# A change to a kernel

A Trainium2 kernel in raw Bass. Each change is traced through the code before it is run; then its result is given, and at the end why.

## The inputs

From the reference program:

~~~python
D_MODEL = 2048
BATCH = 1
SEQ = 256
DEPTH = 2
GRID_W = 64
CTX_LEN = 256
D_MLSTM = D_MODEL // 2
N_MLSTM_HEADS = 4
MLSTM_HEAD_DIM = D_MLSTM // N_MLSTM_HEADS
MLSTM_CHUNK = 64
QK_CONV = 3
N_DIR = 2
D_POOL = D_MODEL - D_MLSTM
POOL_WINDOWS = (2, 4, 8, 16)
N_POOL_GROUPS = len(POOL_WINDOWS)
POOL_GROUP_DIM = D_POOL // N_POOL_GROUPS
N_GATE = 2 * N_DIR * N_MLSTM_HEADS
N_IN_EVEN = 5 * D_MLSTM + N_GATE + 2 * D_POOL
EVEN_SPLITS = (D_MLSTM, 2 * D_MLSTM, 3 * D_MLSTM, 4 * D_MLSTM, 5 * D_MLSTM,
               5 * D_MLSTM + N_GATE, 5 * D_MLSTM + N_GATE + D_POOL)
D_SGU = D_MODEL
N_SGU_HEADS = 8
SGU_HEAD_DIM = D_SGU // N_SGU_HEADS
SGU_CHUNK = 128
N_IN_ODD = 3 * D_SGU
N_EVEN = (DEPTH + 1) // 2
N_ODD = DEPTH // 2
DEEPNORM_ALPHA = (2.0 * DEPTH) ** 0.25
DEEPNORM_BETA = (8.0 * DEPTH) ** -0.25
LN_EPS = 1e-5
DEPTH_2 = 1
PLE_DIM = 256
RMS_EPS = 1e-6
N_HEADS = 16
QK_NOPE_DIM = 128
QK_ROPE_DIM = 64
V_HEAD_DIM = 128
QK_HEAD_DIM = QK_NOPE_DIM + QK_ROPE_DIM
def setup_inputs(seed=0):
    out = dict(first_inputs(seed))
    for name, value in second_inputs(seed + 1).items():
        if name != "x":
            out[name + "_2"] = value
    return out
def setup_inputs(seed=0):
    import zlib
    import numpy as np
    out = dict(_drawn_inputs(seed))
    spreads = {}
    factors = {'ctx': 2.855,
     'conv_qk': 2.719,
     'b_igate': 64.0,
     'mh_norm_g': 5.963,
     'pool_scale': 4.221,
     'sgu_ln_g': 4.774,
     'sgu_ln_b': 7.933,
     'b_sp': 3.501,
     'b_gate_2': 8.0,
     'q_norm_2': 4.816,
     'kv_norm_2': 3.941,
     'b_rg_a_2': 64.0,
     'b_rg_x_2': 64.0,
     'ple_norm_2': 26.025,
     'conv_b_2': 5.63,
     'ffn_norm_2': 2.923}
    for name, (base, spread) in spreads.items():
        noise = np.random.default_rng([zlib.crc32(name.encode()), seed]).standard_normal(out[name].shape)
        drawn = base * np.exp(spread * noise) if base else spread * noise
        out[name] = __import__('jax').numpy.asarray(drawn.astype(out[name].dtype))
    for name, factor in factors.items():
        out[name] = (out[name] * factor).astype(out[name].dtype)
    return out
~~~

## The kernel

This version passes the check below. Parts that the changes do not touch are left out, as marked.

~~~python
from contextlib import ExitStack
import numpy as np
import concourse.bass as bass
from concourse import mybir
F32 = mybir.dt.float32
F32R = mybir.dt.float32r
U32 = mybir.dt.uint32
F16 = mybir.dt.float16
ALU = mybir.AluOpType
ACT = mybir.ActivationFunctionType
AX = mybir.AxisListType.X
P = 128
T = 256
D = 2048
KC = D // P
RING = 4
UNIT = 2048
NBUF = 4
HALF = UNIT // 2
TILES = 4
NH = 4
ALPHA = 4.0 ** 0.25
LN_EPS = 1e-5
# ... lines 24 to 31 left out
TG = 8
GR = 4
# ... lines 34 to 107 left out
        s.u0, s.n0, s.p0, s.t0, s.td, s.ta = u, n, p, t, td, ta
        s.npi, s.ppi = pattern.count("N"), pattern.count("P")
# ... lines 110 to 123 left out
PLAN, N_UNITS, N_SPLIT = plan()
# ... lines 125 to 130 left out
def program(nc, A, out):
    with ExitStack() as ctx:
# ... lines 133 to 141 left out
        hb = [fixed(f"unit_hi{i}", [P, HALF], F32R) for i in range(NBUF)]
        lb = [fixed(f"unit_lo{i}", [P, HALF], F32R) for i in range(NBUF)]
# ... lines 144 to 156 left out
        def zone(name, kb, shape, dt=F32):
            off = z0 + int(kb * KB)
            assert off + int(np.prod(shape[1:])) * 4 <= nc.sbuf_usable_end, (name, off)
            return place(name, shape, dt, off)
        bank = [ctx.enter_context(nc.psum_tensor(f"bank{i}", [P, 512], F32)) for i in range(8)]
        sems = {}
        def S(name):
            if name not in sems:
                sems[name] = ctx.enter_context(nc.semaphore(name))
            return sems[name]
        slot_loaded = [S(f"slot_loaded{i}") for i in range(RING)]
        hi_done, lo_done, half_done = S("hi_done"), S("lo_done"), S("half_done")
        plain_done = S("plain_done")
        tile_free = {"D": S("tile_free_dve"), "A": S("tile_free_act")}
        def V(name, i=0, n=1):
            return vec[:, VOFF[name] + i:VOFF[name] + i + n]
# ... lines 173 to 175 left out
        ident, ones = C("ident"), C("ones")
        def bc(ap, n):
            return ap.unsqueeze(1).to_broadcast([ap.shape[0], n, ap.shape[1]])
        def flat(ap):
            return ap.rearrange("p a b -> p (a b)")
        xl = [zone("xl_hi", 0, [P, KC, T], F32R), zone("xl_lo", 16, [P, KC, T], F32R)]
# ... lines 182 to 185 left out
        vv = zone("v0", 82, [P, 4, NH, 257])
        qq = zone("q0", 98.0625, [P, 8, T])
        vst = zone("vstage", 66, [P, 4, 2, T])
        gi = zone("gate_i", 98, [64, 512])
        gf = zone("gate_f", 100, [64, 512])
        gt = zone("gate_t", 102, [64, 512])
# ... lines 192 to 210 stand in the diff
        ch = zone("cond_parts", 110, [P, KC, 4], F32R)
        acc = zone("ada_acc", 110.25, [P, D])
        acc3 = zone("ada_acc3", 66, [P, D])
        acc4 = zone("ada_acc4", 98, [P, D])
        acc5 = zone("ada_acc5", 32, [P, D])
        accs = {"out0": acc3, "v1": acc4, "z1": acc5}
# ... lines 217 to 250 left out
        W = zone("peer_w", 32, [P, I2, T])
# ... lines 252 to 285 left out
        def _(sp):
            sp.dma_start(cond[:], A["cond"]).then_inc(S("cond_in"), 16)
            def release(s, pos, it):
                if s.pattern[pos] == "N":
                    n = s.n0 + s.pattern[:pos].count("N")
                    sp.wait_ge(lo_done, 2 * (n + it * s.npi) + 2)
                else:
                    p = s.p0 + s.pattern[:pos].count("P")
                    sp.wait_ge(plain_done, p + it * s.ppi + 1)
# ... lines 295 to 316 left out
            for g in range(NG):
                sp.wait_ge(S("final"), g + 1)
                sp.dma_start(out[:, g * GR:(g + 1) * GR, :], h[:, g * GR:(g + 1) * GR, :]).then_inc(S("out_done"), 16)
            sp.wait_ge(S("out_done"), 16 * NG)
        def iterations(eng, s, body, mid=None, peel=0):
# ... lines 322 to 333 left out
        def _(pool):
# ... lines 335 to 342 left out
            pool.wait_ge(lo_done, 2 * NFIRST)
            for s in ORDER[1:]:
                if s.npi:
                    def body(it, last):
                        for j in range(s.npi):
# ... lines 348 to 351 left out
                            for f in range(2):
                                b = (2 * (s.n0 + j) + f) % NBUF
                                pool.wait_ge(hi_done, 2 * n + f + 1)
                                pool.tensor_tensor(lb[b][:], ring[slot][:, f * HALF:(f + 1) * HALF],
                                                   hb[b][:].bitcast(F32), ALU.subtract).then_inc(lo_done, 1)
# ... lines 357 to 364 left out
        def _(pe):
# ... lines 366 to 372 left out
            def n_unit(s, movs, per_tile, it, j):
                n_tiles = s.tiles // len(movs)
                n = s.n0 + j + it * s.npi
                for f in range(2):
                    b = (2 * (s.n0 + j) + f) % NBUF
                    pe.wait_ge(lo_done, 2 * n + f + 1)
                    for i in range(8 * f, min(8 * f + 8, n_tiles * per_tile)):
# ... lines 380 to 383 left out
                        if k == 0:
                            pe.wait_ge(tile_free[s.eng], s.base + tile[-1] + 1 + it * (s.npi * s.tiles))
                        for w, x in ((hb, 0), (hb, 1), (lb, 0)):
                            for m, mv in enumerate(movs):
                                mm = pe.matmul(bank[(s.t0 + tile[m]) % TILES][:, 0:T],
                                               w[b][:, (i % 8) * P:(i % 8 + 1) * P], mv[x][:, k, :],
                                               start=(k == 0 and w is hb and x == 0),
                                               stop=(k == per_tile - 1 and w is lb))
                    mm.then_inc(half_done, 1)
            def ada_sum(b):
                name, n = (("v", 8), ("k", 16), ("up", 4), ("out0", 8), ("v1", 8), ("z1", 8))[b]
                pe.wait_ge(plain_done, PLAN[name].p0 + n)
                a = accs.get(name, acc)
                for c in range(KC):
# ... lines 398 to 408 stand in the diff
                    for pos, kind in enumerate(s.pattern):
                        if kind == "P":
                            continue
                        n_unit(s, movs, per_tile, it, j)
                        if extra is not None:
                            extra(it, j)
                        j += 1
                iterations(pe, s, body, mid, 1 if name in SPLITS else 0)
# ... lines 417 to 421 left out
            def feature_sum(src, dst, ready, value, done):
                n = src.shape[1]
                for k in range(n):
                    if k % GR == 0 and (k == 0 or n == KC):
                        pe.wait_ge(S(ready), value + k // GR)
                    mm = pe.matmul(dst, ones, src[:, k, :], start=(k == 0), stop=(k == n - 1))
                mm.then_inc(S(done), 1)
            def acc_sum(dst, value, done):
                pe.wait_ge(S("h_acc"), value)
                pe.matmul(dst, ones, hacc[:], start=True, stop=True).then_inc(S(done), 1)
            def ada_unit(n, g, i):
                b = i // 4
                rows = bank[4 + b]
                if i % 4 == 0 and g:
                    pe.wait_ge(S("ada_rows"), 2 * (g - 1) + b + 1)
                for f in range(2):
                    u = (2 * n + f) % NBUF
                    pe.wait_ge(lo_done, 2 * n + f + 1)
# ... lines 440 to 445 left out
                    mm.then_inc(half_done, 1)
# ... lines 447 to 456 left out
            def both_sets(dst, w, b, i, mvs, k, first, last):
                for w_, x in ((w[0], 0), (w[0], 1), (w[1], 0)):
                    for m, mv in enumerate(mvs):
                        mm = pe.matmul(dst[:, m * T:(m + 1) * T], w_[b][:, (i % 8) * P:(i % 8 + 1) * P], mv[x][:, k, :],
                                       start=(first and w_ is w[0] and x == 0 and m == 0), stop=(last and w_ is w[1]),
                                       skip_group_check=True)
# ... lines 463 to 465 left out
            for n, (kind, g, i) in enumerate(FIRST):
# ... lines 467 to 473 left out
                for f in range(2):
                    b = (2 * n + f) % NBUF
                    pe.wait_ge(lo_done, 2 * n + f + 1)
# ... lines 477 to 479 left out
                    mm.then_inc(half_done, 1)
            n = PLAN["gates"].n0
            for f in range(2):
                b = (2 * n + f) % NBUF
                pe.wait_ge(lo_done, 2 * n + f + 1)
                for i in range(8 * f, 8 * f + 8):
                    mm = both_sets(bank[7], (hb, lb), b, i, (xl, xc), i, i == 0, i == KC - 1)
                mm.then_inc(half_done, 1)
            sv = PLAN["v"]
            def v_transposes(i):
                if i < 4:
                    pe.wait_ge(S("v_lead"), 2 * (i + 1))
                else:
                    pe.wait_ge(tile_free["D"], TILES + sv.td + 2 * (i - 3))
# ... lines 494 to 503 left out
            for d in range(2):
                for t in range(4):
                    mm = pe.matmul(bank[5][:, (d * 4 + t) * 4:(d * 4 + t) * 4 + 4],
                                   gi[:, t * P:(t + 1) * P], ident[0:64, 32 * d:32 * d + 4],
                                   start=True, stop=True, skip_group_check=True)
            mm.then_inc(S("gate_cols"), 1)
            run("k", [xl, xc], extra=lambda it, j: v_transposes(j + 5) if j < 3 else None)
            ada_sum(1)
            pe.wait_ge(S("rows_ready"), 1)
            for d in range(2):
                for t in range(2):
                    at_ = 32 + (d * 2 + t) * 4
                    mm = pe.matmul(bank[5][:, at_:at_ + 4], erow[:, t * P:(t + 1) * P],
# ... lines 517 to 524 stand in the diff
            pe.wait_ge(S("mod_ready"), NG + 1)
            for i in range(2 * NH):
                pick = ident[0:64, 32 * (i % 2) + i // 2:32 * (i % 2) + i // 2 + 1].to_broadcast([64, P])
                mm = pe.matmul(bank[4 + i // 2][:, (i % 2) * T:(i % 2 + 1) * T], pick, mrow[:], start=True, stop=True,
                               skip_group_check=True)
                if i % 2:
                    mm.then_inc(S("bc_done"), 1)
            w = slot_wait("poolw")
            pe.wait_ge(S("pooled"), 1)
            pe.wait_ge(tile_free["A"], TILES + PLAN["poolw"].ta)
            pe.wait_ge(tile_free["D"], TILES + PLAN["poolw"].td)
# ... lines 536 to 542 left out
            mm.then_inc(plain_done, 1)
            def scores(hd):
                if hd >= 1:
                    pe.wait_ge(S("probs_ready"), 2 * hd)
                for t in range(4):
                    for c in range(2):
                        mm = pe.matmul(bank[5 + t // 2][:, (t % 2) * T:(t % 2 + 1) * T],
                                       kk[:, 2 * hd + c, t * P:(t + 1) * P], qq[:, 2 * hd + c, :],
                                       start=(c == 0), stop=(c == 1), skip_group_check=True)
                mm.then_inc(S("scores_done"), 1)
            def prob_value(i):
                hd, d = i // 2, i % 2
                pe.wait_ge(S("probs_ready"), i + 1)
                if i >= 2:
                    pe.wait_ge(S("h_half") if d == 0 else S("h_tok"), hd)
                for c in range(2):
                    tiles = ([0, 1, 2], [0, 1, 2, 3])[c] if d == 0 else ([0, 1, 3, 2], [0, 1, 3])[c]
                    for n, t in enumerate(tiles):
                        mm = pe.matmul(bank[2 * (i % 2) + c][:, 0:257], pt[i % 2][:, t, c * P:(c + 1) * P], vv[:, t, hd, :],
# ... lines 562 to 600 stand in the diff
            run("v1", [xl])
            acc_sum(bank[5][:, 0:T], 2, "lnv_sum")
            feature_sum(sq1, bank[6][:, 0:T], "lnv_in", 1, "lnv_sum")
            run("u1", [xl], mid=(1, lambda: ada_sum(4)))
            pe.wait_ge(S("v1_norm"), NG)
# ... lines 606 to 653 left out
            def between_q(it, j):
                if 1 <= j <= 4:
                    for i in (2 * j - 2, 2 * j - 1):
                        pe.wait_ge(tile_free["D"], TILES + PLAN["uq"].td + i + 1)
# ... lines 658 to 662 left out
            pe.wait_ge(tile_free["D"], TILES + PLAN["ao"].td)
# ... lines 664 to 680 left out
            def att_values(hd):
# ... lines 682 to 686 left out
                pe.matmul(bank[5 + hd % 2][:, P:T], vt2[:, 1, hd * P:(hd + 1) * P], ptt[hd % 2][:, T:T + P],
                          start=False, stop=True, skip_group_check=True).then_inc(S("att_o"), 1)
# ... lines 689 to 700 left out
            pe.wait_ge(tile_free["D"], TILES + PLAN["rg"].td)
            for c in range(KC):
# ... lines 703 to 705 left out
                ma = pe.matmul(b[:, 0:T], wa[:, c * P:(c + 1) * P], xcv[:, c, :], start=True, stop=True,
                               skip_group_check=True)
                mx_ = pe.matmul(b[:, T:2 * T], wx[:, c * P:(c + 1) * P], xcv[:, c, :], start=True, stop=True,
                                skip_group_check=True)
# ... lines 710 to 722 left out
            pe.wait_ge(tile_free["D"], TILES + PLAN["sk"].td)
# ... lines 724 to 738 left out
            for r in range(2):
# ... lines 740 to 758 left out
                pe.wait_ge(tile_free["A"], TILES + s.ta)
                pe.wait_ge(S("g_used"), (r + 1) * (T // TG) + 2)
                def body(it, first, r=r, s=s):
                    for j in range(4):
                        n = s.n0 + j + it * 4
                        pe.wait_ge(S("wr_ready"), r * I2 + j + 1 + it * 4)
                        for f in range(2):
# ... lines 766 to 774 left out
                            mm.then_inc(half_done, 1)
# ... lines 776 to 784 left out
        def _(act):
            def hi(n, place):
                slot, loads, n_static = place
                act.wait_ge(slot_loaded[slot], 16 * loads)
                for f in range(2):
                    b = (2 * n_static + f) % NBUF
                    act.wait_ge(half_done, 2 * n + f + 1)
                    act.activation(hb[b][:], ring[slot][:, f * HALF:(f + 1) * HALF], ACT.Copy).then_inc(hi_done, 1)
            def ahead(s, j, it, last):
                L = len(s.pattern)
                n = s.n0 + j + 1 + it * s.npi
                if j + 1 < s.npi:
                    u = s.u0 + s.npos[j + 1]
                    hi(n, (u % RING, u // RING + 1 + it * (L // RING), s.n0 + j + 1))
                elif not last:
                    u = s.u0 + s.npos[0]
                    hi(n, (u % RING, u // RING + 1 + (it + 1) * (L // RING), s.n0 + s.npi))
                else:
                    u = first_n_after(s)
                    if u is not None :
                        hi(n, (u % RING, u // RING + 1, s.n0 + s.npi * s.iters))
            def by_group(dst, src, func, ready, before, done):
                for g in range(NG):
                    act.wait_ge(S(ready), before + g + 1)
                    act.activation(flat(dst[:, g * GR:(g + 1) * GR, :]), flat(src[:, g * GR:(g + 1) * GR, :]), func
                                   ).then_inc(S(done), 1)
            roots = [0]
            def root(ap):
                roots[0] += 1
                act.preload_act_table(ACT.Sqrt)
                act.wait_ge(S("var_ready"), roots[0])
                act.activation(ap, ap, ACT.Sqrt).then_inc(S("root_done"), 1)
            def run(name, evac=None, first=(), mid=None, table=None):
                s = PLAN[name]
                if table is not None:
                    act.preload_act_table(table)
                def body(it, last):
                    for j in range(s.npi):
                        ahead(s, j, it, last)
                        if evac is not None:
                            act.wait_ge(half_done, NBUF + 2 * (s.n0 + j + it * s.npi) + 2)
                            i = j + it * s.npi
                            evac(i, bank[(s.t0 + j) % TILES][:, 0:T]).then_inc(tile_free["A"], 1)
                        if first and isinstance(it, int) and it == 0 and j < len(first):
                            first[j]()
                iterations(act, s, body, mid, 1 if first else 0)
            def at_chunk(t, i):
                if isinstance(i, int):
                    return t[:, i, :]
                return t[:, bass.ds(i, 1), :].rearrange("p a t -> p (a t)")
            act.wait_ge(S("cond_in"), 16)
            act.activation(flat(cond[:]), flat(cond[:]), ACT.Silu).then_inc(S("cond_ready"), 1)
            act.wait_ge(S("cond_ready"), 1)
            act.activation(ch[:, :, 0:2], cond[:], ACT.Copy).then_inc(S("cond_ready"), 1)
            act.wait_ge(S("init"), 1)
            s0 = PLAN["first"]
            def ada_row(b):
                act.activation(arow[:, b, :], bank[4 + b][0:4, :], ACT.Copy).then_inc(S("ada_rows"), 1)
# ... lines 843 to 847 left out
            for n in range(NFIRST + 1):
                for g in range(NG):
                    for b in range(2):
                        end = FIRST.index(("A", g, 4 * b + 3))
                        if n == end + 2:
                            act.wait_ge(half_done, NBUF + 2 * end + 2)
# ... lines 854 to 866 left out
            act.activation(gw[:], gt[:], ACT.Exp, scale=-1.0).then_inc(S("gate_exp"), 1)
            run("v")
            act.wait_ge(S("gate_rows"), 2)
            act.activation(erow[:], erow[:], ACT.Exp, scale=-1.0).then_inc(S("rows_ready"), 1)
            def alpha_x(i):
                if i:
                    act.wait_ge(S("h1_ready"), 1)
                act.activation(flat(h[:]), flat(h[:]), ACT.Copy, scale=ALPHA).then_inc(S(f"ax{i}"), 1)
            run("k", first=(lambda: alpha_x(0),))
            run("q")
            act.wait_ge(tile_free["D"], TILES + PLAN["q"].td)
# ... lines 878 to 893 stand in the diff
                    act.wait_ge(S("num_done"), i - 1)
                for t in range(4):
                    ins = act.activation(pt[i % 2][:, t, :], mb[:, i, :], ACT.Exp, scale=-1.0,
                                         bias=acol[:, d, t, hd:hd + 1])
# ... lines 898 to 922 stand in the diff
            by_group(xl[0], tx, ACT.Copy, "xm1_tmp", 0, "xm1_hi")
            run("v1", first=(lambda: alpha_x(1),))
            by_group(sq1, vf, ACT.Square, "lnv_c", 0, "lnv_in")
            root(rstd[:])
            run("u1", lambda i, ps: act.activation(at_chunk(uu, i), ps, ACT.Copy))
            run("z1", lambda i, ps: act.activation(at_chunk(zz, i), ps, ACT.Silu), table=ACT.Silu)
            by_group(yh[0], uu, ACT.Copy, "y1", 0, "y1_hi")
            run("out1")
            by_group(sq0, h, ACT.Square, "ln1_c", 0, "ln1_in")
# ... lines 932 to 940 left out
            def c_square(i, a, b, dst):
                act.wait_ge(S("c_evac"), i)
                act.activation(flat(csq[:, dst:dst + b - a, :]), flat(cr[:, a:b, :]), ACT.Square).then_inc(S("csq"), 1)
            def c_hi(i, a, b, dst):
                act.wait_ge(S("c_norm"), i)
                act.activation(flat(cn[0][:, dst:dst + b - a, :]), flat(cr[:, a:b, :]), ACT.Copy).then_inc(S("cn_hi"), 1)
# ... lines 947 to 954 left out
            def o_hi(hd):
                act.wait_ge(S("att_o"), hd + 1)
                act.activation(oh[0][:, hd, :], bank[5 + hd % 2][:, 0:T], ACT.Copy).then_inc(S("o_hi"), 1)
# ... lines 958 to 970 left out
            act.activation(lam_s[:], lam_s[:], ACT.Exp, scale=-1.0).then_inc(S("lam_exp"), 1)
            for c in range(KC):
                if c < KC - 1:
                    act.wait_ge(S("rg_done"), c + 1)
                else:
                    act.wait_ge(plain_done, PLAN["rg"].p0 + 2)
                b = bank[5 + c % 2]
                act.activation(xr[:, c, :], b[:, 0:T], ACT.Sigmoid, bias=V("b_ra", c)).then_inc(S("rg_r"), 1)
                if c >= 2:
                    act.wait_ge(S("ix_used"), c - 1)
                act.activation(rw[:, c % 2, :], b[:, T:2 * T], ACT.Sigmoid, bias=V("b_rx", c)).then_inc(S("rg_used"), 1)
            def decay():
                act.wait_ge(S("la_ready"), 1)
                act.activation(flat(xr[:]), flat(la[:]), ACT.Exp).then_inc(S("a_ready"), 1)
            def tanh():
                act.wait_ge(S("a_ready"), 1)
                act.activation(flat(la[:]), flat(la[:]), ACT.Tanh).then_inc(S("a_ready"), 1)
            def mult_root():
                act.wait_ge(S("m2_ready"), 1)
                act.activation(flat(la[:]), flat(la[:]), ACT.Sqrt).then_inc(S("mult_ready"), 1)
# ... lines 991 to 996 left out
            run("yr", lambda i, ps: act.activation(at_chunk(yr, i), ps, ACT.Gelu_apprx_tanh),
                table=ACT.Gelu_apprx_tanh)
            act.wait_ge(S("scanned"), 1)
            run("gr", lambda i, ps: act.activation(at_chunk(xr, i), ps, ACT.Sigmoid, bias=gate_bias(16 + i)),
                table=ACT.Sigmoid)
# ... lines 1002 to 1007 left out
            def gate_exp():
                act.wait_ge(S("topk_done"), 1)
                act.activation(flat(bv[:].rearrange("p t h k -> p t (h k)")),
                               flat(bv[:].rearrange("p t h k -> p t (h k)")), ACT.Exp).then_inc(S("gate_e"), 1)
                act.preload_act_table(ACT.Gelu_apprx_tanh)
            for r in range(2):
# ... lines 1014 to 1016 left out
                def u_body(it, last, r=r, s=s):
                    for j in range(4):
                        ahead(s, j, it, last)
                        act.wait_ge(half_done, NBUF + 2 * (s.n0 + j + it * 4) + 2)
                        act.activation(at_chunk(W, j + it * 4), bank[(s.t0 + j) % TILES][:, 0:T],
                                       ACT.Gelu_apprx_tanh).then_inc(tile_free["A"], 1)
# ... lines 1023 to 1025 left out
                def v_body(it, last, r=r, s=s):
                    for j in range(4):
                        act.wait_ge(half_done, NBUF + 2 * (s.n0 + j + it * 4) - 2)
# ... lines 1029 to 1042 left out
        def _(dve):
            seq_sem = S("dve_seq")
            seq = [0, 0]
            def go(ins):
                seq[0] += 1
                return ins.then_inc(seq_sem, 1)
            def sync():
                dve.wait_ge(seq_sem, seq[1] + seq[0])
# ... lines 1051 to 1066 left out
            def ada(s, j, it):
# ... lines 1068 to 1089 left out
            def run(name, evac, per=0, after=None):
                s = PLAN[name]
                def body(it):
                    for j in range(s.npi):
                        ada(s, j, it)
                        for tl in range(s.tiles):
                            f = 1
                            if s.tiles > 2 or name == "uq":
                                f = ((tl + 1) * PER_TILE[name] - 1) // 8
                            if tl == 0 or s.tiles > 2 or name == "uq":
                                dve.wait_ge(half_done, NBUF + 2 * (s.n0 + j + it * s.npi) + f + 1)
                            i = j * s.tiles + tl + it * (s.npi * s.tiles)
                            evac(i, bank[(s.t0 + j * s.tiles + tl) % TILES][:, 0:T], j * s.tiles + tl
                                 ).then_inc(tile_free["D"], 1)
                        if after is not None and j in after:
                            after[j]()
                loop(s.iters, per, body)
# ... lines 1107 to 1159 left out
                dve.wait_ge(tile_free["D"], TILES + s.td + i)
# ... lines 1161 to 1163 left out
                dve.wait_ge(tile_free["D"], TILES + s.td + i)
# ... lines 1165 to 1167 left out
                dve.wait_ge(tile_free["D"], TILES + s.td + s.npi * s.iters * s.tiles)
                event("h_acc")
            def event(name):
                sync()
                dve.memset(tick[:], 0.0).then_inc(S(name), 1)
                dve.wait_ge(S(name), events.setdefault(name, 0) + 1)
                events[name] += 1
            events = {}
            for i, (sem_, n) in enumerate(((half_done, NBUF), (tile_free["D"], TILES), (tile_free["A"], TILES),
                                           (S("v_tok"), 1), (S("g_done"), 2), (S("g_used"), 2),
                                           (S("init"), 1))):
# ... lines 1179 to 1181 left out
            def modulated(g):
# ... lines 1183 to 1185 left out
                for b, first, one in ((0, 16, 1.0), (1, 0, 0.0)):
                    cols = bank[6][:, 16 * b:16 * b + 16].rearrange("p (c s) -> p c s", s=4)
# ... lines 1188 to 1219 left out
            dve.wait_ge(half_done, NBUF + 2 * s.n0 + 2)
            for m in range(2):
# ... lines 1222 to 1225 left out
                dve.tensor_copy(gf[:, a:a + T], ps[64:128, 0:T]).then_inc(tile_free["D"], 1)
            dve.wait_ge(tile_free["D"], TILES + 2)
# ... lines 1228 to 1235 left out
            def v_step(j):
                if j >= 1:
                    ada(sv, j, 0)
                dve.wait_ge(half_done, NBUF + 2 * (sv.n0 + j) + 2)
                for m in range(2):
                    dve.tensor_copy(vst[:, j, m, :], bank[(sv.t0 + 2 * j + m) % TILES][:, 0:T]
                                    ).then_inc(tile_free["D"], 1)
# ... lines 1243 to 1280 left out
            def k_body(it):
                for j in range(s.npi):
                    ada(s, j, it)
                    dve.wait_ge(half_done, NBUF + 2 * (s.n0 + j + it * s.npi) + 2)
                    for m in range(2):
                        conv3("conv_k", kk, it * s.npi + j, bank[(s.t0 + 2 * j + m) % TILES][:, 0:T], T - m * T
                              ).then_inc(tile_free["D"], 1)
# ... lines 1288 to 1297 left out
            dve.wait_ge(half_done, NBUF + 2 * PLAN["q"].n0)
            go(dve.memset(upad[:], 0.0)); sync()
            run("up", lambda i, ps, _: dve.tensor_copy(
                at(upad, i).rearrange("p (r c) -> p r c", r=4)[:, :, PAD:PAD + ROW],
                ps.rearrange("p (r c) -> p r c", r=4)))
            dve.wait_ge(tile_free["D"], TILES + PLAN["zp"].td)
# ... lines 1304 to 1311 left out
            for g in range(4):
# ... lines 1313 to 1319 left out
                go(dve.tensor_tensor(oth[:, :, 0:ROW], res[:, :, PAD:PAD + ROW],
                                     bc(C("invcnt", g * ROW, (g + 1) * ROW), 8), ALU.mult)); sync()
                go(dve.tensor_tensor(u[:, :, PAD:PAD + ROW], oth[:, :, 0:ROW], u[:, :, PAD:PAD + ROW], ALU.subtract))
                sync()
            event("pooled")
            dve.wait_ge(plain_done, PLAN["poolw"].p0 + 1)
            dve.wait_ge(tile_free["A"], TILES + PLAN["poolw"].ta)
# ... lines 1327 to 1333 stand in the diff
                nums = bank[2 * (i % 2)], bank[2 * (i % 2) + 1]
                dve.wait_ge(S("num_done"), i + 1)
                for c in range(2):
                    go(dve.scalar_tensor_tensor(dcol[:, d, c:c + 1], nums[c][:, T:T + 1], -1.0,
                                                ecol[:, d, c, hd:hd + 1], ALU.mult, ALU.max))
                sync()
                for c in range(2):
                    go(dve.tensor_tensor(dcol[:, d, c:c + 1], nums[c][:, T:T + 1], dcol[:, d, c:c + 1], ALU.max))
                sync()
                go(dve.reciprocal(dcol[:, d, :], dcol[:, d, :]))
                if d == 0:
                    event("den_f")
                    return
# ... lines 1347 to 1354 stand in the diff
                dve.wait_ge(S("gexp"), i + 1)
                a = pt[i % 2]
                for t, q in ((2, 0), (3, 1)):
                    go(dve.scalar_tensor_tensor(a[:, t, q * P:(q + 1) * P], a[:, t, q * P:(q + 1) * P], 1.0, tri[d],
                                                ALU.min, ALU.mult))
                sync()
                if d == 0:
                    dve.wait_ge(S("scores_done"), hd + 1)
                for b in range(2):
                    go(dve.scalar_tensor_tensor(a[:, 2 * b:2 * b + 2, :],
# ... lines 1365 to 1410 stand in the diff
                s = PLAN[name]
                acc_start()
                def evac(i, ps, _):
                    go(dve.scalar_tensor_tensor(at(h, i), ps, mcol(col + i, 0), at(h, i), ALU.mult, ALU.add)); sync()
# ... lines 1415 to 1418 left out
            residual("out0", 32)
# ... lines 1420 to 1449 left out
            dve.wait_ge(tile_free["A"], TILES + PLAN["z1"].ta)
            for c in range(KC):
                b_sp = slot_sp[:, HALF + (c // 2) * P:HALF + (c // 2 + 1) * P]
                dve.wait_ge(S("sgu_done"), c + 1)
                dve.tensor_tensor(vst1[:, c % 2, :].rearrange("p (n t) -> p n t", n=2),
                                  bank[4 + c % 4][:, 0:T].rearrange("p (n t) -> p n t", n=2), bc(b_sp, 2), ALU.add
                                  ).then_inc(S("sgu_read") if c < KC - 1 else plain_done, 1)
                if c < KC - 1:
                    dve.wait_ge(S("sgu_read"), c + 1)
                else:
                    dve.wait_ge(plain_done, PLAN["wsp"].p0 + 1)
# ... lines 1461 to 1464 left out
            for g in range(NG):
                for j in range(GR * g, GR * (g + 1)):
                    ada(s, j, 0)
                dve.wait_ge(tile_free["A"], TILES + PLAN["z1"].ta + GR * (g + 1))
# ... lines 1469 to 1488 left out
            def c_ready(n):
                dve.wait_ge(tile_free["D"], TILES + PLAN["cc"].td + n)
# ... lines 1491 to 1540 left out
            dve.wait_ge(tile_free["D"], TILES + PLAN["ao"].td)
# ... lines 1542 to 1580 left out
            def conv4(i, ps, _):
                x = at(xcv, i)
                go(dve.tensor_scalar(x, ps, vcol("conv_w", 48 + i), vcol("conv_b", i), ALU.mult, ALU.add)); sync()
                for j in (2, 1, 0):
                    ins = dve.scalar_tensor_tensor(at(xcv, i, 3 - j, T), ps[:, 0:T - 3 + j], vcol("conv_w", 16 * j + i),
# ... lines 1586 to 1604 left out
                    dve.wait_ge(tile_free["A"], TILES + PLAN["ga"].ta + c + 1)
# ... lines 1606 to 1620 left out
            dve.wait_ge(tile_free["A"], TILES + PLAN["gr"].ta)
# ... lines 1622 to 1625 left out
            dve.wait_ge(tile_free["A"], TILES + PLAN["ro"].ta)
# ... lines 1627 to 1630 left out
            dve.wait_ge(tile_free["D"], TILES + PLAN["wo"].td)
# ... lines 1632 to 1715 left out
            for r in range(2):
# ... lines 1717 to 1728 left out
                def gated(i, k, r=r):
                    dve.wait_ge(S("g_done"), r * groups + 3 + i)
                    w_ = W[:, :, bass.ds(i * TG, TG)]
                    dve.scalar_tensor_tensor(w_, bank[5 + k][:, :].rearrange("p (t i) -> p i t", t=TG), 1.0 / GATE_UP,
                                             w_, ALU.mult, ALU.mult).then_inc(S("g_used"), 1)
# ... lines 1734 to 1737 left out
                dve.wait_ge(tile_free["A"], TILES + PLAN[f"peer_v{r}"].ta)
# ... lines 1739 to 1757 left out
                dve.wait_ge(half_done, NBUF + 2 * (s.n0 + s.npi * s.iters))
# ... lines 1759 to 1769 left out
            dve.wait_ge(tile_free["A"], TILES + PLAN["pp"].ta)
# ... lines 1771 to 1780 left out
def units(w, per=1):
    k, n = w.shape
    a = w.reshape(k // P, P, n // P // per, per, P).transpose(2, 1, 3, 0, 4)
    return a.reshape(n // P // per, P, -1)
def feature_major(x):
    return np.ascontiguousarray(np.asarray(x).reshape(x.shape[0], -1, P).transpose(2, 1, 0))
def constants():
    c = {"ident": np.eye(P), "ones": np.ones((P, P)), "tri_u": np.triu(np.ones((P, P))),
         "tri_l": np.tril(np.ones((P, P))), "iota": np.tile(np.arange(P), (P, 1))}
# ... lines 1790 to 1807 left out
    return (np.concatenate([c[n] for n, _ in CON], 1).astype(np.float32),
            np.concatenate([c2[n] for n, _ in CON2], 1).astype(np.float32))
def layout(a):
    f = np.float32
    w = np.zeros((N_UNITS, P, UNIT), f)
    def put(name, ns, ps=None):
        s = PLAN[name]
        if ns is not None:
            at = [s.u0 + it * len(s.pattern) + p for it in range(s.iters) for p in s.npos]
            w[at[:len(ns)], :, :ns.shape[2]] = ns
        if ps is not None:
            at = [s.u0 + it * len(s.pattern) + p for it in range(s.iters)
                  for p, kind in enumerate(s.pattern) if kind == "P"]
            w[at, :, :ps.shape[2]] = ps
    ada = a["ada_w"].reshape(2, KC, P, 3, D).transpose(0, 3, 1, 2, 4).reshape(6, KC, P, D)
    we = a["w_in_even"][0]
# ... lines 1824 to 1826 left out
    for n, (kind, g, i) in enumerate(FIRST):
        if kind == "A":
            k = 4 * (i % 4)
            lead[n] = ada[1 - i // 4][k:k + 4, :, 512 * g:512 * (g + 1)].transpose(1, 0, 2).reshape(P, UNIT)
        else:
            lead[n] = vw[GR * g:GR * (g + 1)].transpose(1, 0, 2).reshape(P, UNIT)
    put("first", lead)
    g = np.zeros((D, P), f)
    gc = 5 * m
    for kind in range(2):
        for d in range(2):
            g[:, 64 * kind + 32 * d:64 * kind + 32 * d + 4] = we[:, gc + 8 * kind + 4 * d:gc + 8 * kind + 4 * d + 4]
# ... lines 1839 to 1849 stand in the diff
    put("z1", units(wo[:, 2 * D:]), ada[5, 8:16])
    sp = np.concatenate([a["w_sp"][0].transpose(2, 0, 1).reshape(P, -1),
                         np.broadcast_to(a["b_sp"][0].reshape(1, -1), (P, 8 * P))], 1)
    put("wsp", None, sp[None])
    put("out1", units(a["w_out_odd"][0]))
    wi = a["w_in_2"][0]
    kr = wi[:, 1280:1344]
    put("cc", units(np.concatenate([wi[:, 768:1280], kr, kr, wi[:, 0:768]], 1)))
# ... lines 1858 to 1909 left out
~~~

## The check

Each version is built for the chip and then run in the instruction-level simulator with its race detector on. The run must end, and the outputs must be finite and agree with the reference within bounds. A version can fail by a data race, a semaphore race, a deadlock, NaN or inf, wrong values, a read of memory that it has not written, or a refusal by the build. The simulator fills memory that was never written with NaN and refuses most reads of bytes that still belong to an earlier tile.

## Change 1, to the kernel above

~~~diff
--- before.py
+++ after.py
@@ -192,19 +192,19 @@
         gw = zone("gate_w", 104, [64, 512])
         gp = zone("gate_p", 106, [64, 512])
         gq = zone("gate_q", 108, [64, 512])
-        sigo = zone("sig_o", 32, [P, 8, T])
+        sigo = zone("sig_o", 32, [P, 2, NH, T])
         y0 = zone("y0", 40, [P, KC, T])
-        silm, silp = y0[:, 0:8, :], y0[:, 8:16, :]
+        silp, silm = y0[:, 0:8, :], y0[:, 8:16, :]
         upad = zone("u_pad", 56, [P, 8, 4 * ROWP])
         ps_ = [zone("pool_a", 106.0625, [P, 8, ROWP]), zone("pool_b", 108.5625, [P, 8, ROWP])]
-        pt = [zone("probs0", 0, [P, 4, T]), zone("probs1", 4, [P, 4, T])]
-        hs = zone("h_sum", 8, [P, 8, T])
-        mb = zone("m_rows", 16, [P, 2 * NH, T])
-        hk = [zone("h_tok0", 24, [P, 2, T]), zone("h_tok1", 26, [P, 2, T])]
-        ecol = zone("e_cols", 112, [P, 2, 2, NH])
-        dcol = zone("den_cols", 112.0625, [P, 2, 2])
-        hq = zone("h_sq", 28, [P, 2, T])
-        hr = zone("h_rstd", 108, [P, 4, T])
+        pt = [zone("probs0", 56, [P, 4, T]), zone("probs1", 60, [P, 4, T])]
+        hk = zone("h_tok", 8, [P, NH, 2, T])
+        mb = zone("m_rows", 106.0625, [P, 2 * NH, T])
+        ecol = zone("e_cols", 114.0625, [P, 2, 2, NH])
+        dcol = zone("den_cols", 114.125, [P, 2, 2])
+        bst = zone("h_stats", 114.1875, [P, 2, 6])
+        hmv = zone("h_mean_var", 114.25, [P, NH, 2, 2])
+        hvar = zone("h_rstd", 114.3125, [P, NH, 2])
         hacc = zone("h_acc", 116.25, [P, T])
         hsq = zone("h_square", 117.25, [P, T])
         arow = zone("ada_rows", 114, [4, 2, 512])
@@ -398,11 +398,28 @@
                     mm = pe.matmul(bank[4][:, 64 + b * KC + c:65 + b * KC + c], a[:, c * P:(c + 1) * P],
                                    ones[:, 0:1], start=True, stop=True, skip_group_check=True)
                 mm.then_inc(S("ada_sum"), 1)
-            def run(name, movs=None, per_tile=KC, extra=None, mid=None):
+            def o_tokens():
+                s = PLAN["o"]
+                pe.wait_ge(tile_free["D"], TILES + s.td)
+                for j in range(s.npi):
+                    n = s.n0 + j
+                    for f in range(2):
+                        u = (2 * n + f) % NBUF
+                        pe.wait_ge(lo_done, 2 * n + f + 1)
+                        for q in range(2):
+                            k = 4 * (j % 4) + 2 * f + q
+                            for w_, x in ((hb, 0), (hb, 1), (lb, 0)):
+                                for t in range(2):
+                                    mm = pe.matmul(bank[(s.t0 + 2 * (j // 4) + t) % TILES][:],
+                                                   xl[x][:, k, t * P:(t + 1) * P], w_[u][:, q * 512:(q + 1) * 512],
+                                                   start=(k == 0 and w_ is hb and x == 0),
+                                                   stop=(k == KC - 1 and w_ is lb))
+                        mm.then_inc(half_done, 1)
+            def run(name, movs=None, per_tile=KC, extra=None, mid=None, early=False):
                 s = PLAN[name]
                 if s.td:
                     pe.wait_ge(tile_free["D"], TILES + s.td)
-                if s.ta:
+                if s.ta and not early:
                     pe.wait_ge(tile_free["A"], TILES + s.ta)
                 def body(it, last):
                     j = 0
@@ -517,8 +534,8 @@
                                    ident[0:64, 32 * d:32 * d + 4], start=True, stop=True, skip_group_check=True)
             mm.then_inc(S("gate_cols"), 1)
             run("q", [xl])
-            run("o", [xl])
-            run("zm", [xl])
+            o_tokens()
+            run("zm", [xl], early=True)
             run("up", [xl])
             ada_sum(2)
             run("zp", [xl])
@@ -562,39 +579,34 @@
                                        start=(n == 0), stop=(n == len(tiles) - 1), skip_group_check=True)
                 mm.then_inc(S("num_done"), 1)
             def turn_head(g):
-                pe.wait_ge(S("h_tok"), g + 1)
+                pe.wait_ge(S("head_norm"), g + 1)
                 if g:
-                    pe.wait_ge(S("hn_in"), g)
+                    pe.wait_ge(S("head_y"), g)
                 for c in range(2):
                     for t in range(2):
-                        mm = pe.transpose(bank[4][:, c * T + t * P:c * T + (t + 1) * P], hk[g % 2][:, t, c * P:(c + 1) * P],
+                        mm = pe.transpose(bank[4][:, c * T + t * P:c * T + (t + 1) * P], hk[:, g, t, c * P:(c + 1) * P],
                                           ident)
                 mm.then_inc(S("h_turned"), 1)
-            def head_sum(g, r):
-                pe.wait_ge(S("hn_in") if r == 0 else S("hn_sq"), g + 1)
-                if r == 0 and g:
-                    pe.wait_ge(S("var_ready"), g)
-                for c in range(2):
-                    mm = pe.matmul(bank[7][:, r * T:(r + 1) * T], ones, hs[:, 2 * g + c, :] if r == 0 else hq[:, c, :],
-                                   start=(c == 0), stop=(c == 1), skip_group_check=True)
-                mm.then_inc(S("hn_sum"), 1)
             pe.wait_ge(S("qk_silu"), 2)
             pe.wait_ge(S("v_tok"), 8 + 1)
             pe.wait_ge(S("scan_in"), 2)
             pe.wait_ge(S("bc_kept"), NH)
             scores(0)
-            pe.wait_ge(S("yp_done"), 1)
-            for i in range(2 * NH + 3):
-                if i % 2 == 1 and i // 2 + 1 < NH:
-                    scores(i // 2 + 1)
-                if i < 2 * NH:
-                    prob_value(i)
-                if i >= 2 and i % 2 == 0 and (i - 2) // 2 < NH:
-                    turn_head((i - 2) // 2)
-                if i >= 3 and i % 2:
-                    head_sum((i - 3) // 2, 0)
-                if i >= 4 and i % 2 == 0:
-                    head_sum((i - 4) // 2, 1)
+            pe.wait_ge(S("y0"), 2)
+            prob_value(0)
+            scores(1)
+            prob_value(1)
+            prob_value(2)
+            scores(2)
+            prob_value(3)
+            prob_value(4)
+            prob_value(5)
+            scores(3)
+            prob_value(6)
+            turn_head(0)
+            prob_value(7)
+            for g in range(1, NH):
+                turn_head(g)
             run("out0", [xl], extra=lambda it, j: ada_sum(3) if j == 14 else None)
             acc_sum(bank[5][:, 0:T], 1, "ln0_sum")
             feature_sum(sq0, bank[6][:, 0:T], "ln0_in", 1, "ln0_sum")
@@ -878,16 +890,28 @@
             act.activation(flat(kk[:]), flat(kk[:]), ACT.Silu).then_inc(S("qk_silu"), 1)
             act.wait_ge(tile_free["D"], TILES + PLAN["o"].td)
             act.activation(flat(qq[:]), flat(qq[:]), ACT.Silu).then_inc(S("qk_silu"), 1)
-            run("o", lambda i, ps: act.activation(at_chunk(sigo, i), ps, ACT.Sigmoid), table=ACT.Sigmoid)
+            act.preload_act_table(ACT.Sigmoid)
+            s = PLAN["o"]
+            for j in range(s.npi):
+                ahead(s, j, 0, True)
+                if j % 4 == 3:
+                    act.wait_ge(half_done, NBUF + 2 * (s.n0 + j) + 2)
+                    for t in range(2):
+                        for q in range(2):
+                            act.activation(sigo[:, t, j // 4 * 2 + q, :],
+                                           bank[(s.t0 + 2 * (j // 4) + t) % TILES][:, q * T:(q + 1) * T], ACT.Sigmoid
+                                           ).then_inc(tile_free["A"], 1)
             run("zm", lambda i, ps: act.activation(at_chunk(silm, i), ps, ACT.Silu), table=ACT.Silu)
             run("up")
             run("zp", lambda i, ps: act.activation(at_chunk(silp, i), ps, ACT.Silu), table=ACT.Silu)
             act.preload_act_table(ACT.Exp)
+            act.wait_ge(S("pooled"), 1)
             for b in range(NH):
                 act.wait_ge(S("bc_done"), b + 1)
                 act.activation(flat(mb[:, 2 * b:2 * b + 2, :]), bank[4 + b][:], ACT.Copy).then_inc(S("bc_kept"), 1)
             act.wait_ge(S("bc_kept"), NH)
             act.wait_ge(S("scan_in"), 1)
+            act.wait_ge(plain_done, PLAN["poolw"].p0 + 1)
             def weights(i):
                 hd, d = i // 2, i % 2
                 if i >= 2:
@@ -898,25 +922,31 @@
                 ins.then_inc(S("gexp"), 1)
             def forward_h(hd):
                 act.wait_ge(S("den_f"), hd + 1)
-                if hd >= 2:
-                    act.wait_ge(S("h_turned"), hd - 1)
                 for c in range(2):
-                    ins = act.activation(hk[hd % 2][:, c, :], bank[c][:, 0:T], ACT.Copy, scale=dcol[:, 0, c:c + 1])
+                    ins = act.activation(hk[:, hd, c, :], bank[c][:, 0:T], ACT.Copy, scale=dcol[:, 0, c:c + 1])
                 ins.then_inc(S("h_half"), 1)
+            def y_hi(g):
+                act.wait_ge(S("y0"), g + 1)
+                act.activation(flat(xl[0][:, g * GR:(g + 1) * GR, :]), flat(y0[:, g * GR:(g + 1) * GR, :]), ACT.Copy
+                               ).then_inc(S("y0_hi"), 1)
             weights(0)
-            for i in range(2 * NH + 3):
-                if i + 1 < 2 * NH:
-                    weights(i + 1)
-                if i >= 1 and i % 2 and (i - 1) // 2 < NH:
-                    forward_h((i - 1) // 2)
-                if i >= 3 and i % 2:
-                    g = (i - 3) // 2
-                    act.wait_ge(S("hc"), g + 1)
-                    act.activation(flat(hq[:]), flat(hs[:, 2 * g:2 * g + 2, :]), ACT.Square
-                                   ).then_inc(S("hn_sq"), 1)
-                if i >= 4 and i % 2 == 0:
-                    root(hr[:, (i - 4) // 2, :])
-            by_group(xl[0], y0, ACT.Copy, "y0", 0, "y0_hi")
+            weights(1)
+            forward_h(0)
+            y_hi(0)
+            weights(2)
+            weights(3)
+            weights(4)
+            forward_h(1)
+            y_hi(1)
+            weights(5)
+            weights(6)
+            forward_h(2)
+            weights(7)
+            root(hvar[:, 0:3, :])
+            forward_h(3)
+            root(hvar[:, 3:4, :])
+            y_hi(2)
+            y_hi(3)
             run("out0")
             by_group(sq0, h, ACT.Square, "ln0_c", 0, "ln0_in")
             root(rstd[:])
@@ -1327,7 +1357,8 @@
             for c in range(8):
                 go(dve.scalar_tensor_tensor(silp[:, c, :], bank[c // 2][:, (c % 2) * T:(c % 2 + 1) * T],
                                             V("pool_s", c), silp[:, c, :], ALU.mult, ALU.mult))
-            event("yp_done")
+            event("y0")
+            event("y0")
             tri = {0: C("tri_u"), 1: C("tri_l")}
             def h_math(i):
                 hd, d = i // 2, i % 2
@@ -1347,8 +1378,8 @@
                 sync()
                 dve.wait_ge(S("h_half"), hd + 1)
                 for c in range(2):
-                    go(dve.scalar_tensor_tensor(hk[hd % 2][:, c, :], nums[c][:, 0:T], dcol[:, d, c:c + 1],
-                                                hk[hd % 2][:, c, :], ALU.mult, ALU.add))
+                    go(dve.scalar_tensor_tensor(hk[:, hd, c, :], nums[c][:, 0:T], dcol[:, d, c:c + 1],
+                                                hk[:, hd, c, :], ALU.mult, ALU.add))
                 event("h_tok")
             def probs(i):
                 hd, d = i // 2, i % 2
@@ -1365,46 +1396,62 @@
                                                 bank[5 + b][:].rearrange("p (t q) -> p t q", t=2), 1.0 / 16,
                                                 a[:, 2 * b:2 * b + 2, :], ALU.mult, ALU.mult))
                 event("probs_ready")
-            def head_gate(g):
+            def head_stats(g):
+                go(dve.tensor_tensor(hk[:, g, :, :], hk[:, g, :, :], sigo[:, :, g, :], ALU.mult)); sync()
+                for t in range(2):
+                    go(dve.bn_stats(bst[:, t, :], hk[:, g, t, :]))
+                sync()
+                for t in range(2):
+                    go(dve.bn_aggr(hmv[:, g, t, :], bst[:, t, :]))
+                sync()
+                go(dve.tensor_scalar(hvar[:, g, :], hmv[:, g, :, 1], LN_EPS, None, ALU.add))
+                if g >= 2:
+                    event("var_ready")
+            def head_norm(g):
+                if g in (0, 3):
+                    n = 1 if g else 3
+                    dve.wait_ge(S("root_done"), 1 if g == 0 else 2)
+                    go(dve.reciprocal(hvar[:, g:g + n, :], hvar[:, g:g + n, :])); sync()
+                for t in range(2):
+                    go(dve.tensor_scalar(hk[:, g, t, :], hk[:, g, t, :], hmv[:, g, t, 0:1], hvar[:, g, t:t + 1],
+                                         ALU.subtract, ALU.mult))
+                event("head_norm")
+            def head_y(g):
                 dve.wait_ge(S("h_turned"), g + 1)
-                go(dve.tensor_tensor(hs[:, 2 * g:2 * g + 2, :], bank[4][:].rearrange("p (c t) -> p c t", c=2),
-                                     sigo[:, 2 * g:2 * g + 2, :], ALU.mult))
-                event("hn_in")
-            def head_centre(g):
-                x = hs[:, 2 * g:2 * g + 2, :]
-                dve.wait_ge(S("hn_sum"), 2 * g + 1)
-                go(dve.scalar_tensor_tensor(x, bc(bank[7][:, 0:T], 2), -1.0 / 256, x, ALU.mult, ALU.add))
-                event("hc")
-            def head_var(g):
-                dve.wait_ge(S("hn_sum"), 2 * g + 2)
-                go(dve.tensor_scalar(hr[:, g, :], bank[7][:, T:2 * T], 1.0 / 256, LN_EPS, ALU.mult, ALU.add))
-                event("var_ready")
-                return events["var_ready"]
-            def head_out(g, value):
-                x = hs[:, 2 * g:2 * g + 2, :]
-                dve.wait_ge(S("root_done"), value)
-                go(dve.reciprocal(hr[:, g, :], hr[:, g, :])); sync()
-                go(dve.tensor_tensor(x, x, bc(hr[:, g, :], 2), ALU.mult)); sync()
-                for c in (2 * g, 2 * g + 1):
-                    go(dve.scalar_tensor_tensor(silm[:, c, :], hs[:, c, :], V("mh_g", c), silm[:, c, :],
-                                                ALU.mult, ALU.mult))
+                for c in range(2):
+                    go(dve.scalar_tensor_tensor(silm[:, 2 * g + c, :], bank[4][:, c * T:(c + 1) * T], V("mh_g", 2 * g + c),
+                                                silm[:, 2 * g + c, :], ALU.mult, ALU.mult))
+                event("head_y")
                 if g % 2:
                     event("y0")
-            for i in range(2 * NH + 3):
-                if i < 2 * NH:
-                    probs(i)
-                if 1 <= i <= 2 * NH:
-                    h_math(i - 1)
-                if i >= 4 and i % 2 == 0:
-                    value = head_var((i - 4) // 2)
-                if i >= 3 and i % 2:
-                    head_centre((i - 3) // 2)
-                if 2 <= i <= 2 * NH and i % 2 == 0:
-                    head_gate((i - 2) // 2)
-                if i >= 4 and i % 2 == 0:
-                    head_out((i - 4) // 2, value)
-            for g in range(2):
-                event("y0")
+            probs(0)
+            probs(1)
+            h_math(0)
+            probs(2)
+            probs(3)
+            h_math(1)
+            h_math(2)
+            head_stats(0)
+            probs(4)
+            h_math(3)
+            probs(5)
+            h_math(4)
+            head_stats(1)
+            h_math(5)
+            head_stats(2)
+            probs(6)
+            head_norm(0)
+            probs(7)
+            head_norm(1)
+            h_math(6)
+            head_norm(2)
+            head_y(0)
+            h_math(7)
+            head_y(1)
+            head_stats(3)
+            head_y(2)
+            head_norm(3)
+            head_y(3)
             lo_rest("out0")
             dve.wait_ge(S("ax0"), 1)
             def residual(name, col):
@@ -1839,11 +1886,14 @@
     put("gates", units(g))
     cols = {"q": 0, "k": m, "v": 2 * m, "o": 3 * m, "zm": 4 * m, "up": gc + 16, "zp": gc + 16 + m}
     rows = {"v": ada[4, 0:8], "k": ada[3], "q": ada[2, 0:4], "o": ada[2, 4:8], "zm": ada[2, 8:12], "up": ada[2, 12:16]}
-    for name in ("v", "k", "q", "o", "zm", "up", "zp"):
+    ow = we[:, cols["o"]:cols["o"] + m].reshape(4, 4, P, 2, 512).transpose(3, 0, 2, 1, 4).reshape(8, P, UNIT)
+    put("o", ow, rows["o"])
+    for name in ("v", "k", "q", "zm", "up", "zp"):
         put(name, units(we[:, cols[name] + (512 if name == "v" else 0):cols[name] + m]), rows.get(name))
     pw = a["pool_w"][0].reshape(4, 2, P, 2, P).transpose(2, 0, 1, 3, 4).reshape(1, P, -1)
     put("poolw", None, pw)
-    put("out0", units(a["w_out_even"][0]), ada[4, 8:16])
+    w0 = a["w_out_even"][0]
+    put("out0", units(np.concatenate([w0[m:], w0[:m]])), ada[4, 8:16])
     wo = a["w_in_odd"][0]
     put("u1", units(wo[:, 0:D]))
     put("v1", units(wo[:, D:2 * D]), ada[5, 0:8])
~~~

### Trace

1. The hunks in order.
- Zones: `sigo` becomes [P,2,NH,T] at 32. `silp`/`silm` swap halves of `y0`. `pt` moves to 56/60, `hk` is one [P,NH,2,T] at 8, and `mb` moves to 106.0625. `ecol`, `dcol`, `bst`, `hmv` and `hvar` sit at 114.06 to 114.35. `hs`, `hq` and `hr` go.
- PE: `o_tokens` makes o token-major, `run` gains `early`, and zm uses it.
- PE: `turn_head` now waits `head_norm`/`head_y`, `head_sum` is gone, and the head schedule is written out.
- ACT: new o evacuation, added waits on `pooled` and `plain_done`, new `y_hi`, two roots.
- DVE: two `y0` events follow silp; `head_stats`, `head_norm` and `head_y` replace the old head code.
- Host: `ow` packing, and the row halves of `w_out_even` exchanged.

2. Does `ow` match the matmul? `reshape(4,4,P,2,512).transpose(3,0,2,1,4)` gives unit j = 4*half + kgroup, with four 512-wide k chunks per partition. PE uses `k = 4 * (j % 4) + 2 * f + q` with columns `q*512`. For j=0, f=1, q=1, k=3 is the fourth chunk. For j=7, f=1, q=1, k=15 is the last of half 1. The output is [128 tokens, 512 features], one full bank, legal at 512 fp32. Start comes once per bank at k=0 (hb, x=0) and stop at k=15 with lb; the two open groups lie in different banks.

3. Are o's buffers and counters kept? Each f waits `lo_done` 2n+f+1 and increments `half_done` once on its last matmul; the Trainium skill's TensorE page says matmuls complete in program order. The loop covers `s.npi` only. Eight N units and four P rows in a ring of 4 suggest a single iteration of length 12, though the plan itself is not printed. ACT makes 2*2*2 = 8 `tile_free["A"]` increments, the old eight.

4. Can `early=True` let zm overwrite an unread o bank? o group 0 uses t0 and t0+1, group 1 t0+2 and t0+3, and zm starts again at t0 after eight tiles. `n_unit` waits `s.base + tile[-1] + 1`. With base equal to ta = 8 (its definition is unseen) and a count starting at 4, zm tile 0 needs 9, which is five evacuations. Bank t0 is free after two. Tile 1 needs six (free after four), tile 2 seven (free after six), tile 3 eight (free after eight). Every bank is covered. The s.ta wait missing from `o_tokens` concerns the first A-tile stream in the visible order, so ta looks to be 0.

5. Memory moves. `vv` ends at 98.0625 and `qq` at 106.0625, where `mb` begins; `mb` ends at 114.0625. `mb` lies over the pool buffers, and `act.wait_ge(S("pooled"), 1)` closes that. The part over `ada_acc` was read by `ada_sum(2)`, which precedes the bc matmuls on PE. Could `mrow` lie below `mb`? Its zone is unseen; since pooling runs beside the bc matmuls, it cannot be under the pool buffers. `ecol` is 64 B and ends at 114.125, `dcol` 16 B, `bst` 48 B ending near 114.234, `hmv` 64 B ending at 114.3125, `hvar` 32 B. None overlap. `arow` is early data.

6. `pt` at 56 to 64 covers `upad`, still read by the poolw matmuls. ACT waits `plain_done, PLAN["poolw"].p0 + 1` before `weights(0)`, and DVE's use ended at `pooled`. That wait cannot starve: PE's bc and poolw work needs no `bc_kept`.

7. `hk` covers xl_hi chunks 8 to 15. `forward_h(0)` comes after poolw, hence after every projection read. `y_hi(0)` and `y_hi(1)` write 0 to 8 KB, disjoint from `hk`. `y_hi(2)` overwrites heads 0 and 1; it waits `y0` 3, sent after `head_y(1)`, which has seen `h_turned` 2. `y_hi(3)` waits 4, after all four turns.

8. Does the written schedule deadlock? First trips: w0, w1, then p0, p1 give `probs_ready` 2, and pv0, scores(1), pv1 run. h0 gives `den_f` 1, fh0 `h_half` 1. w2 needs `num_done` 1 and w3 needs 2. p2 lets pv2 run, `num_done` 3, so w4 passes. p3, h1 give `h_tok` 1, so scores(2) and pv3 run. h2 gives `den_f` 2, then fh1; w5 needs 4.

9. Middle: p4 runs after scores(2); pv4 has `h_half` 2; h3 gives `h_tok` 2; p5, pv5. h4 gives `den_f` 3. w6 needs 5, fh2 follows, w7 needs 6. h5 needs `h_half` 3. `head_stats(2)` sends `var_ready` 1. p6 has scores(3), released by `probs_ready` 6. The root follows w7, so `head_norm(0)` gets `root_done` 1.

10. Last: turn 0 has `head_norm` 1; p7 allows pv7 with `h_tok` 3. h6 gives `den_f` 4, fh3 follows the first root and gives `h_half` 4. `head_y(0)`, h7, `head_y(1)` run; `head_stats(3)` gives `var_ready` 2, the second root `root_done` 2, then `head_norm(3)`, turn 3 and `head_y(3)`. No cycle appears. The old PE wait on `var_ready` g from zero shows that no root came earlier. Later DVE root waits are partly unseen; the old code took its value from `events`, not a literal.

11. PSUM reuse with the old waits gone. Banks 0/1: pv4 waits `h_half` 2, and DVE's h2 reads precede `den_f`. Banks 2/3: pv5 waits `h_tok` 2. Scores banks wait for the second `probs` of the previous head. Bank 4: turn g waits `head_y` g. Before out0, turn 3's wait for `head_norm` 4 follows h7, which itself waited `h_half` 4, so banks 0 to 3 are idle. `dcol[:,0]` is rewritten by h2 only after h1 saw `h_half` 1.

12. DVE arithmetic and hazards. Is a same-engine read-after-write exposed? The skill's VectorE page says DRAIN does not protect it. `head_stats` syncs after the product, the stats and the aggregate; the last add is followed by an event or by later syncs before the root. `bn_stats` on 256 values gives 6 words and `bn_aggr` mean and population variance, matching the old 1/256 sums. `(x - mean) * rstd` on token partitions takes [P,1] scalars. Roots cover `hvar` 0:3, all written, then 3:4. Each `head_y` has one PSUM operand.

13. Values: `sigo[:, :, g, :]` is [P,2,256], features of head g = 2*(j//4)+q. Gating comes before normalisation, as before. The transposes restore feature-major. Pool chunks 0 to 7 and mLSTM chunks 8 to 15 match `np.concatenate([w0[m:], w0[:m]])`. Two `y0` events then heads 1 and 3 total four, so four `y0_hi` remain for `lo_rest`.

14. No fault was found. The riskiest access is `y_hi(2)` over live `hk`, closed by `act.wait_ge(S("y0"), g + 1)`. The remaining doubt lies in the unseen plan fields, the hidden zones and later root counts. The forecast is a pass.

Verdict before the run: it passes the check (chance of passing: 83 in 100).

### Result

The version passed the check. It also gave the right result on a Trainium2 chip.

## Why change 1 passed

A near version read memory that it had not written, or went out of bounds:

~~~text
RuntimeError: Attempt to read data for sbuf tensor q0_80 (id: 37) accessed memory that's potentially conflicting with
  - m_rows_96 (line 136, 
~~~

From that version to this one:

~~~diff
--- before.py
+++ after.py
@@ -200,10 +200,10 @@
         pt = [zone("probs0", 56, [P, 4, T]), zone("probs1", 60, [P, 4, T])]
         hk = zone("h_tok", 8, [P, NH, 2, T])
-        mb = zone("m_rows", 106, [P, 2 * NH, T])
-        ecol = zone("e_cols", 114, [P, 2, 2, NH])
-        dcol = zone("den_cols", 114.0625, [P, 2, 2])
-        bst = zone("h_stats", 114.125, [P, 2, 6])
-        hmv = zone("h_mean_var", 114.1875, [P, NH, 2, 2])
-        hvar = zone("h_rstd", 114.25, [P, NH, 2])
+        mb = zone("m_rows", 106.0625, [P, 2 * NH, T])
+        ecol = zone("e_cols", 114.0625, [P, 2, 2, NH])
+        dcol = zone("den_cols", 114.125, [P, 2, 2])
+        bst = zone("h_stats", 114.1875, [P, 2, 6])
+        hmv = zone("h_mean_var", 114.25, [P, NH, 2, 2])
+        hvar = zone("h_rstd", 114.3125, [P, NH, 2])
         hacc = zone("h_acc", 116.25, [P, T])
         hsq = zone("h_square", 117.25, [P, T])
~~~

The easiest place to break was the tight packing after `qq = zone("q0", 98.0625, [P, 8, T])`. That tile takes 8 * 256 * 4 = 8192 bytes a partition, so it ends at 106.0625. The change moves the kept gate rows next to it, with `mb = zone("m_rows", 106.0625, [P, 2 * NH, T])`, and the two tiles only touch.

The near version placed `m_rows` at 106. Its first 64 bytes, 16 fp32 values, then lay over the tail of `qq` chunk 7. ACT fills `mb` from the banks before it signals `bc_kept`. PE waits `bc_kept` before `scores(0)`, and `scores(3)` still reads chunk 7 as `qq[:, 2 * hd + c, :]`. The message names `q0` as read and `m_rows` as conflicting. The reading instruction is not named; `scores(3)` is likely.

The rule comes from the code's live ranges and from the message: bytes still to be read through one tile may not be written meanwhile through another. Semaphores cannot repair that overlap.

The small tiles moved up by the same 64 bytes. `ecol` ends at 114.125, where `dcol` begins, and `hvar` ends at 114.34375. The old pool buffers under `mb` are closed by `act.wait_ge(S("pooled"), 1)`.

The trace in hindsight. The forecast was right. Step 5 decided it: it recounts `qq` to 106.0625, "where `mb` begins", the very boundary the near version crossed.

Step 14 ranks `y_hi(2)` over live `hk` as riskiest. Its closing wait is real, but the demonstrated risk was the 64-byte boundary.

Step 5's place for `mrow` is a guess: the pool argument does not cover all of `mb`. Steps 3 and 4 rest on unprinted plan fields, and step 10 on unseen DVE root waits. Step 12 takes population variance for granted. The pass, with the right result on the chip, settles these doubts for this version.

To carry over. When a change moves a hand-placed buffer next to one still to be read, compute the neighbour's end in bytes, fractions of a KiB included, and check every later read of that neighbour.
